# A change to a kernel

A Trainium2 kernel in raw Bass. Each change is traced through the code before it is run; then its result is given, and at the end why.

## The inputs

From the reference program:

~~~python
D_MODEL = 2048
BATCH = 1
SEQ = 256
DEPTH = 1
DIFF_HEADS = 8
DIFF_D = 64
NSA_HEADS = 8
NSA_KV = 2
NSA_GROUP = NSA_HEADS // NSA_KV
NSA_DK = 128
NSA_DV = 128
CMP_LEN = 32
CMP_STRIDE = 16
CMP_HIDDEN = 256
SLC_LEN = 64
SLC_TOPK = 16
WINDOW = 512
N_BUCKETS = 32
MAX_DISTANCE = 128
D_FF = 5632
CONV_W = 3
Q_BLOCK = 128
EPS = 1e-6
NEG = -1e30
FORCE = 1e30
TINY = 1e-30
DIFF_QK = DIFF_HEADS * 2 * DIFF_D
DIFF_V = DIFF_HEADS * 2 * DIFF_D
NSA_Q = NSA_HEADS * NSA_DK
NSA_K = NSA_KV * NSA_DK
NSA_V = NSA_KV * NSA_DV
N_GATES = NSA_HEADS * 3
SPLIT_SIZES = (DIFF_QK, DIFF_QK, DIFF_V, NSA_Q, NSA_K, NSA_V, NSA_K, NSA_V, NSA_K, NSA_V, N_GATES)
IN_COLS = 2 * DIFF_QK + DIFF_V + NSA_Q + 3 * (NSA_K + NSA_V) + N_GATES
MIX_WIDTH = DIFF_HEADS * 2 * DIFF_D + NSA_HEADS * NSA_DV
ATTN_WIDTH = D_MODEL // 2
HEAD_DIM = 64
N_Q_HEADS = ATTN_WIDTH // HEAD_DIM
N_KV_HEADS = 2
GROUP = N_Q_HEADS // N_KV_HEADS
KV_WIDTH = N_KV_HEADS * HEAD_DIM
WINDOW_2 = 128
BLOCK = 128
def setup_inputs(seed=0):
    out = dict(first_inputs(seed))
    for name, value in second_inputs(seed + 1).items():
        if name != "x":
            out[name + "_2"] = value
    return out
def setup_inputs(seed=0):
    import zlib
    import numpy as np
    out = dict(_drawn_inputs(seed))
    spreads = {}
    factors = {'lambda_q2': 8.0,
     'cmp_pos_k': 8.0,
     'conv_b': 5.884,
     'rnn_lb_logits_2': 8.0,
     'rnn_norm_gain_2': 3.908}
    for name, (base, spread) in spreads.items():
        noise = np.random.default_rng([zlib.crc32(name.encode()), seed]).standard_normal(out[name].shape)
        drawn = base * np.exp(spread * noise) if base else spread * noise
        out[name] = __import__('jax').numpy.asarray(drawn.astype(out[name].dtype))
    for name, factor in factors.items():
        out[name] = (out[name] * factor).astype(out[name].dtype)
    return out
~~~

## The kernel

This version passes the check below. Parts that the changes do not touch are left out, as marked.

~~~python
import math
import numpy as np
import concourse.bass as bass
from concourse import mybir
from contextlib import ExitStack
F32 = mybir.dt.float32
F32R = mybir.dt.float32r
I32 = mybir.dt.int32
ALU = mybir.AluOpType
ACT = mybir.ActivationFunctionType
AX = mybir.AxisListType
P = 128
D = 2048
S = 256
TT = S // P
KC = D // P
# ... lines 17 to 43 left out
NW = 512
TC = TILE // NW
FW = 256
FC = TILE // FW
# ... lines 48 to 51 left out
IN2_BLOCKS += [("tok", C_IR, NW), ("tok", C_IR + NW, NW), ("tok", C_GR, NW), ("tok", C_GR + NW, NW)]
# ... lines 53 to 63 left out
IN1_BLOCKS += [("feat", C_NQ + 256 * i, 256) for i in range(1, 4)] + [("tok", C_DV, NW)]
for _i in range(4):
    IN1_BLOCKS += [("feat", C_DQ + 256 * _i, 256), ("feat", C_DK + 256 * _i, 256)]
IN1_BLOCKS += [("tok", C_DV + NW, NW)]
# ... lines 68 to 86 left out
LAST = slice(3 * NW, 4 * NW)
LAST_BANK = {"out1": 6, "down1b": 6, "out2": 2, "down2b": 6}
TURN_BANK = {"n2": (2, 3, 4, 5, 6, 7, 2, 3), "n3": (2, 3, 4, 5, 6, 7, 2, 3), "n4": (4, 5, 6, 7, 2, 3, 4, 5)}
# ... lines 90 to 102 left out
class Gemm:
    def __init__(self, kind, first, blocks, tiles, acc=0, turned=0):
        self.kind, self.first, self.blocks, self.tiles, self.acc = kind, first, blocks, tiles, acc
        self.turned = turned
# ... lines 107 to 158 left out
def build(nc, w, out, scratch, roots):
# ... lines 160 to 162 left out
    def ev(name):
        if name not in sems:
            sems[name] = ctx.enter_context(nc.semaphore(name))
        return sems[name]
    with ctx:
# ... lines 168 to 189 left out
        actT = sb("actT", [P, KC, 2 * S], F32R, here)
# ... lines 191 to 234 left out
        sig_g = sb("sig_g", [P, TT, NW], F32, mixer2)
# ... lines 236 to 252 left out
        def spans_of(e, first=0, heads=HR):
            n = (HR * S) >> e
            at = slice(n // HR * first, n // HR * (first + heads))
# ... lines 256 to 261 left out
        both = ExitStack()
# ... lines 263 to 269 left out
        PS = ctx.enter_context(nc.psum_tensor("PS", [P, 8, 512], F32))
# ... lines 271 to 275 left out
        GAIN = {"n1": 0, "n2": 16, "n3": 32, "n4": 48, "attn": 64, "subln": 72, "rnn": 73, "one": 74}
        C_LB = 76
        def gain_of(turn, c):
            if turn == "mix1":
                at = GAIN["subln"] if c < HD else GAIN["one"]
            elif turn == "mix2":
                at = GAIN["attn"] + c if c < 8 else GAIN["rnn"]
            else:
                at = GAIN[turn] + c
            return cols[:, at:at + 1]
        def src_of(turn, t, c):
            if turn == "mix1":
                return DV[:, t, c * P:(c + 1) * P]
            if turn == "mix2":
# ... lines 290 to 297 left out
        def width(name, b):
            return NW
        def used(n):
            return n + SPLITS
        def tok_order(eng, name, tile, take, before, defer, extra, ahead, beside=None):
# ... lines 303 to 333 left out
        def place(name, i, b):
            if i is None:
                return b * NW, b, b % 2, width(name, b)
            return i * (2 * NW) + b * NW, i * 2 + b, b, NW
        def span(start, size):
            return slice(start, start + size) if isinstance(start, int) else bass.ds(start, size)
# ... lines 340 to 364 left out
        def in1_tok_dst(k):
            return (VS[:, :, :], VWG[:, :, :], DV[:, :, 0:NW], DV[:, :, NW:2 * NW])[IN1_TOK[k]]
# ... lines 367 to 377 left out
        def tok_dst(k):
            return (KV[:, :, :], IR[:, :, 0:NW], IR[:, :, NW:2 * NW], GR[:, :, 0:NW], GR[:, :, NW:2 * NW])[TOK_NO[k]]
        block = ctx.enter_context(nc.Block())
        @block.sync
        def _(sp):
# ... lines 383 to 414 left out
            for n in range(REGION1_TILES):
                if n < IN1_TILES:
                    k, j = in1_block(n)
                    kind, col, wd = IN1_BLOCKS[k]
                    chunks = TC if kind == "tok" else FC
                    src = w["w_in"][0][chunks * j * P:chunks * (j + 1) * P, col:col + wd]
                else:
                    b, q = out1_tile(n)
                    chunks, wd, row = TC, NW, (TC * q + 8) % KC
                    src = w["w_out"][0][row * P:(row + TC) * P, b * NW:(b + 1) * NW]
                tile_in(n % STAGES, n, src.rearrange("(c p) n -> p c n", p=P),
                        stage[:, n % STAGES, 0:chunks * wd].rearrange("p (c n) -> p c n", c=chunks))
# ... lines 427 to 430 left out
            for n in range(IN2_TILES):
                k, j = in2_block(n)
                kind, col, wd = IN2_BLOCKS[k]
                chunks = TC if kind == "tok" else FC
                src = w["w_in_2"][0][chunks * j * P:chunks * (j + 1) * P, col:col + wd]
                tile_in(n % STAGES, G["in2"].first + n, src.rearrange("(c p) n -> p c n", p=P),
                        stage[:, n % STAGES, 0:chunks * wd].rearrange("p (c n) -> p c n", c=chunks))
# ... lines 438 to 442 left out
            for k in range(PIECES):
                sp.wait_ge(ev("resid"), 3 * PIECES + k + 1)
                t, at = (0, slice(1024 * k, 1024 * k + 1024)) if k < 2 else (1, slice(512 * (k - 2), 512 * (k - 1)))
# ... lines 446 to 549 left out
        def _(act):
# ... lines 551 to 568 left out
            def passage(name, nxt, turn, nth):
# ... lines 570 to 576 left out
                split_turned(turn, range(0, 8), TURN_BANK[turn])
                if nxt == "in2":
                    first_tile(nxt, 4)
                split_turned(turn, range(8, KC), TURN_BANK[turn])
                squares_of_x(nth, (1,))
            def tok(name, dst, before=None, defer=False, beside=None):
                g = G[name]
                junk = PS[:, 4 * (1 - g.turned):4 * (1 - g.turned) + 4, :]
                def tile(i, b, j, n):
                    s = b * g.tiles + j
                    wd = TC * (width(name, b) if i is None else NW)
# ... lines 588 to 591 left out
                def take(i, b):
# ... lines 593 to 604 left out
                    for t in range(TT):
                        last = nc.scalar.activation(dst[:, t, span(col, wd)], PS[:, 4 * g.turned + 2 * bank + t, 0:wd], ACT.Copy)
# ... lines 607 to 612 left out
            def squares_of_x(n, pieces):
                for k in pieces:
# ... lines 615 to 617 left out
                    half_ = slice(at * 1024, (at + 1) * 1024)
# ... lines 619 to 626 left out
            def split_turned(turn, chunks=range(KC), banks=range(8)):
                for c in chunks:
                    act.wait_ge(ev("turned_" + turn), c // 2 + 1)
                    nc.scalar.activation(actT[:, c, 0:S], PS[:, banks[c // 2], (c % 2) * S:(c % 2 + 1) * S], ACT.Copy,
                                         scale=gain_of(turn, c)).then_inc(ev("acthi_" + turn), 1)
            def feat(name, conv, before=None, beside=None):
# ... lines 633 to 641 left out
                def low_sums(i, s):
                    act.wait_ge(ev("tile_used"), used(i * FT + (g.first + FT)))
                    nc.scalar.activation(lowsum, PS[:, 4 * (s ^ g.turned):4 * (s ^ g.turned) + 4, S:2 * S], ACT.Copy).then_inc(ev("low_out"), 1)
# ... lines 645 to 696 left out
            split_turned("n1", range(8))
            for j in range(AHEAD):
                act.wait_ge(ev(f"landed{j}"), 16)
                nc.scalar.activation(whi[:, j, :], stage[:, j, :], ACT.Copy).then_inc(ev("hi_done"), 1)
                if j < 2:
                    split_turned("n1", range(8 + 4 * j, 12 + 4 * j))
# ... lines 703 to 766 left out
            def branch_high(i):
                act.wait_ge(ev("tile_used"), used(IN1_FIRST[-1] + i + 1))
                for h in (2 * i, 2 * i + 1):
                    act.wait_ge(ev("branch_sum"), h + 1)
                    nc.scalar.activation(actT[:, h, 0:S], branch_out[:, h, :], ACT.Copy).then_inc(ev("acthi_mix1"), 1)
            def diff_high(p):
                act.wait_ge(ev("tile_used"), used(IN1_FIRST[-1] + 4 + p + 1))
                act.wait_ge(ev("turned_mix1"), p + 1)
                for c in (2 * p, 2 * p + 1):
                    nc.scalar.activation(actT[:, HN + c, 0:S], PS[:, DIFF_BANK[p], c % 2 * S:(c % 2 + 1) * S], ACT.Copy,
                                         scale=gain_of("mix1", c)).then_inc(ev("acthi_mix1"), 1)
            def out1_squares(b, end):
# ... lines 779 to 781 left out
                for t in range(TT):
                    last = nc.scalar.activation(work[:, t * NW:(t + 1) * NW], PS[:, 2 * (b % 2) + 4 * (b // 2) + t, :], ACT.Square,
# ... lines 784 to 832 left out
            passage("out1", "up1a", "n2", 1)
# ... lines 834 to 837 left out
            passage("down1b", "in2", "n3", 2)
# ... lines 839 to 852 left out
            def sigmoids(g):
# ... lines 854 to 856 left out
                hs = slice(4 * g, 4 * g + 4)
# ... lines 858 to 860 left out
            def gate_sigmoid(g):
# ... lines 862 to 866 left out
                nc.scalar.activation(sig_g[:, :, :], GR[:, :, g * NW:(g + 1) * NW], ACT.Sigmoid).then_inc(ev("sig_g"), 1)
# ... lines 868 to 884 left out
            def blocks_out():
                act.wait_ge(ev("level_out"), 5)
                for q in range(P // NARROW):
                    at = slice(q * NARROW, (q + 1) * NARROW)
# ... lines 889 to 913 left out
            for n in range(FIRST["in2"], IN2_TILES + AHEAD):
# ... lines 915 to 941 left out
                if n in (89, 90):
                    split_turned("mix2", range(6 * (n - 89), 6 * (n - 88)), MIX2_BANK)
# ... lines 944 to 949 left out
            def last_chunks(j):
                if j == 2:
                    split_turned("mix2", range(12, KC), MIX2_BANK)
            tok("out2", "squares", beside=last_chunks)
            passage("out2", "up2a", "n4", 3)
# ... lines 955 to 961 left out
        def _(dve):
            def first_tile(name, j):
                dve.wait_ge(ev("hi_done"), G[name].first + j + 1)
                wd = in2_width(j) if name == "in2" else TILE
                nc.vector.tensor_tensor(wlo[:, j % SPLITS, 0:wd], stage[:, j, 0:wd], whi[:, j % SPLITS, 0:wd].bitcast(F32), ALU.subtract)\
                    .then_inc(ev("lo_done"), 1)
            def tok(name, add, before=None, extra=None, beside=None):
                g = G[name]
                def tile(i, b, j, n):
                    s = b * g.tiles + j
                    wd = TC * (width(name, b) if i is None else NW)
                    dve.wait_ge(ev("hi_done"), n + 1)
                    nc.vector.tensor_tensor(wlo[:, s % SPLITS, 0:wd], stage[:, s % STAGES, 0:wd],
                                            whi[:, s % SPLITS, 0:wd].bitcast(F32), ALU.subtract).then_inc(ev("lo_done"), 1)
                def take(i, b):
                    col, nb, bank, wd = place(name, i, b)
                    if add:
                        dve.wait_ge(ev("tile_used"), used((nb + 1) * g.tiles + g.first))
                        for t in range(TT):
                            last = nc.vector.tensor_tensor(yacc[:, t, span(col, wd)], PS[:, 4 * g.turned + 2 * bank + t, 0:wd],
# ... lines 982 to 991 left out
            def feat(name, conv, before=None, beside=None):
                g = G[name]
                gT = gT1 if conv else gT2
                def tiles(i, js):
                    for j in js:
                        dve.wait_ge(ev("hi_done"), i * FT + (g.first + j + 1))
                        nc.vector.tensor_tensor(wlo[:, j % SPLITS, :], stage[:, j, :], whi[:, j % SPLITS, :].bitcast(F32),
                                                ALU.subtract).then_inc(ev("lo_done"), 1)
                        if beside is not None and isinstance(i, int) and i == 0:
                            beside(j - 4)
                def join(i, s):
                    dve.wait_ge(ev("low_out"), i + (g.acc + 1))
                    to = pre[:, :, 2:2 + S] if conv else lowsum
                    nc.vector.tensor_tensor(to, PS[:, 4 * (s ^ g.turned):4 * (s ^ g.turned) + 4, 0:S], lowsum, ALU.add).then_inc(ev("pre_done"), 1)
# ... lines 1006 to 1027 left out
                        dve.wait_ge(ev("pre_scaled"), i + (g.acc + 1))
                        nc.vector.scalar_tensor_tensor(post[:, :, :], lowsum, 0.0, lowsum, ALU.max, ALU.mult)\
                            .then_inc(ev("prod"), 1)
                def low_parts(i):
                    k = 2 if conv else 4
                    dve.wait_ge(ev("g_hi"), i + (g.acc + 1))
                    nc.vector.tensor_tensor(gT[:, span(i * k, k), S:2 * S], post[:, 0:k, :],
                                            gT[:, span(i * k, k), 0:S].bitcast(F32), ALU.subtract).then_inc(ev("g_lo"), 1)
                def one(i, s, prev):
                    tiles(i, () if prev is None and before is None else (0, 1, 2, 3))
                    if prev is None and before is not None:
                        before()
                    if prev is not None:
                        join(prev, 1 - s)
                    tiles(i, (4,))
                    if prev is not None and conv:
                        taps(prev)
                    tiles(i, (5,))
                    if prev is not None:
                        product(prev)
                    tiles(i, (6,))
                    if prev is not None:
                        low_parts(prev)
                    tiles(i, (7,))
                one(0, 0, None)
                one(1, 1, 0)
                with dve.Fori(1, g.blocks // 2) as r:
                    one(r * 2, 0, r * 2 - 1)
                    one(r * 2 + 1, 1, r * 2)
                def tail(part):
                    if part == 0:
                        join(g.blocks - 1, 1)
                    if part == 1 and conv:
                        taps(g.blocks - 1)
                    if part == 2:
                        product(g.blocks - 1)
                        low_parts(g.blocks - 1)
                return tail
            def mean_square(k, src, dst, count, ready, n):
                dve.wait_ge(ev(ready), n)
                nc.vector.tensor_scalar(dst, src, 1.0 / count, EPS, ALU.mult, ALU.add).then_inc(ev("var"), 1)
            def root_of_x(k, n):
                dve.wait_ge(ev("ssq"), k)
                me(nc.vector.tensor_reduce(small[:, 0:2], parts[:, :, 4:6], AX.X, ALU.add))
                nc.vector.tensor_scalar(small[:, 2:4], small[:, 0:2], 1.0 / D, EPS, ALU.mult, ALU.add).then_inc(ev("var"), 1)
            def root_beside(name, k, n):
                def beside_tiles(j):
                    if j == 1:
                        root_of_x(k, n)
                return beside_tiles
            def split_turned(turn, chunks=range(KC), banks=range(8)):
                for c in chunks:
                    dve.wait_ge(ev("acthi_" + turn), c // 2 * 2 + 2)
# ... lines 1081 to 1086 stand in the diff
                me(nc.vector.tensor_scalar(small[:, 22:24], small[:, 22:24], 1.0 / D, EPS, ALU.mult, ALU.add))
            def last_part(name, add, t, nxt=None):
                g, n = G[name], NORMED[name]
                psum = PS[:, LAST_BANK[name] + t, :]
                if add:
                    if t == 0:
                        dve.wait_ge(ev("half_tile"), n + 1)
                    else:
                        dve.wait_ge(ev("tile_used"), used(g.first + g.blocks * g.tiles))
                    nc.vector.tensor_tensor(yacc[:, t, LAST], psum, yacc[:, t, LAST], ALU.add).then_inc(ev("acc_free"), 1)
                    if nxt is not None:
                        first_tile(nxt, 1)
                dve.wait_ge(ev("part"), 5 * n + 4 + t)
                nc.vector.scalar_tensor_tensor(small[:, 2 + t:3 + t], parts[:, t, 3:4], 1.0 / D, small[:, 22 + t:23 + t],
                                               ALU.mult, ALU.add).then_inc(ev("var"), 1)
                weighed = nc.vector.tensor_tensor(yacc[:, t, LAST], yacc[:, t, LAST] if add else psum, grow[:, LAST], ALU.mult)
                if add:
                    me(weighed)
                else:
                    weighed.then_inc(ev("acc_free"), 1)
                    dve.wait_ge(ev("acc_free"), g.acc + 6 + t)
                if add and nxt is not None:
                    first_tile(nxt, 2)
                dve.wait_ge(ev("rstd"), {0: 4, 1: 7, 2: 13, 3: 16}[n] + t)
            def residual(name, t, at):
                nc.vector.scalar_tensor_tensor(x[:, t, at], yacc[:, t, at], small[:, 4 + t:5 + t], x[:, t, at],
                                               ALU.mult, ALU.add).then_inc(ev("resid"), 1)
            def passage(name, add, nxt, turn):
                dve.wait_ge(ev("grow_in"), 16 * (NORMED[name] + 1))
                first_parts(name)
                last_part(name, add, 0)
                residual(name, 0, slice(0, 1024))
                first_tile(nxt, 0)
                if not add:
# ... lines 1121 to 1129 stand in the diff
                    split_turned(turn, range(8, 12), TURN_BANK[turn])
                    first_tile(nxt, 4)
                else:
                    first_tile(nxt, 2)
                    split_turned(turn, range(8, 12), TURN_BANK[turn])
                    first_tile(nxt, 3)
                split_turned(turn, range(12, KC), TURN_BANK[turn])
            def me(ins):
                then(dve, "dve", ins)
            def nothing():
                pass
            dve.sem_inc(ev("lo_done"), STAGES)
            dve.sem_inc(ev("acc_free"), 2)
            dve.sem_inc(ev("pre_done"), 2)
            dve.sem_inc(ev("g_lo"), 1)
            dve.wait_ge(ev("urow_mm"), 1)
            nc.vector.memset(urow[:, S:SK], NEG).then_inc(ev("urow"), 1)
            nc.vector.tensor_copy(urow[:, 0:S], PS[0:16, 5, 0:S]).then_inc(ev("urow"), 1)
            dve.wait_ge(ev("vecs_mm"), 1)
            me(nc.vector.tensor_copy(cols[:, 0:74], PS[:, 7, 0:74]))
            me(nc.vector.tensor_scalar(cols[:, 72:73], cols[:, 72:73], 1.0 - LAM_INIT, None, ALU.mult))
            nc.vector.memset(cols[:, 74:75], 1.0).then_inc(ev("gains"), 1)
            split_turned("n1", range(8))
            for j in range(AHEAD):
                dve.wait_ge(ev("hi_done"), j + 1)
                nc.vector.tensor_tensor(wlo[:, j, :], stage[:, j, :], whi[:, j, :].bitcast(F32), ALU.subtract).then_inc(ev("lo_done"), 1)
                if j < 2:
                    split_turned("n1", range(8 + 4 * j, 12 + 4 * j))
            def other_vectors():
                dve.wait_ge(ev("more_vecs_mm"), 1)
                me(nc.vector.tensor_copy(cols[:, C_LB:C_LB + 16], PS[:, 7, 74:90]))
                nc.vector.tensor_copy(convT[:, :, :], PS[:, 6, :].rearrange("p (j f) -> p j f", j=4)[:, :, 0:88])
                nc.vector.tensor_copy(posT[:, :, :], PS[:, 7, 128:192].rearrange("p (v l) -> p v l", v=2)).then_inc(ev("cols"), 1)
            def lambdas():
                dve.wait_ge(ev("lam_in"), 64)
                dve.wait_ge(ev("cols"), 1)
                me(nc.vector.tensor_tensor(lamv[:, 0:2, :], lamv[:, 0:2, :], lamv[:, 2:4, :], ALU.mult))
                me(nc.vector.tensor_tensor(lbs[:, 32:40], cols[:, C_LB:C_LB + 8], cols[:, C_LB + 8:C_LB + 16], ALU.max))
                nc.vector.tensor_tensor(lbs[:, 0:8], cols[:, C_LB:C_LB + 8], lbs[:, 32:40], ALU.subtract)
                nc.vector.tensor_tensor(lbs[:, 8:16], cols[:, C_LB + 8:C_LB + 16], lbs[:, 32:40], ALU.subtract)
                nc.vector.tensor_reduce(small[:, 8:10], lamv[:, 0:2, :], AX.X, ALU.add).then_inc(ev("lam_dot"), 1)
            def lambdas_done():
                dve.wait_ge(ev("early_exp"), 1)
                me(nc.vector.tensor_tensor(small[:, 12:13], small[:, 11:12], small[:, 10:11], ALU.subtract))
                me(nc.vector.tensor_scalar(small[:, 12:13], small[:, 12:13], LAM_INIT, None, ALU.subtract))
                me(nc.vector.tensor_tensor(lbs[:, 32:40], lbs[:, 16:24], lbs[:, 24:32], ALU.add))
                me(nc.vector.reciprocal(lbs[:, 32:40], lbs[:, 32:40]))
                me(nc.vector.tensor_tensor(lbs[:, 32:40], lbs[:, 16:24], lbs[:, 32:40], ALU.mult))
                me(nc.vector.tensor_scalar(lbs[:, 40:48], lbs[:, 32:40], -1.0, 1.0, ALU.mult, ALU.add))
            def root_diagonal():
                dve.wait_ge(ev("rstd"), 1)
                dve.wait_ge(ev("ident_in"), 16)
                for t in range(TT):
# ... lines 1183 to 1262 left out
            def diff_low(p):
                dve.wait_ge(ev("acthi_mix1"), HN + 2 * p + 2)
                for c in (2 * p, 2 * p + 1):
                    nc.vector.scalar_tensor_tensor(actT[:, HN + c, S:2 * S], PS[:, DIFF_BANK[p], c % 2 * S:(c % 2 + 1) * S],
                                                   gain_of("mix1", c), actT[:, HN + c, 0:S].bitcast(F32),
                                                   ALU.mult, ALU.subtract).then_inc(ev("actlo_mix1"), 1)
# ... lines 1269 to 1282 left out
            def compressed_scores():
# ... lines 1284 to 1296 left out
                nc.vector.tensor_tensor(flat_p, flat_p, wide(0), ALU.subtract).then_inc(ev("cmp_shift"), 1)
# ... lines 1298 to 1309 left out
            def branch_low(i):
                dve.wait_ge(ev("acthi_mix1"), 2 * i + 2)
                for h in (2 * i, 2 * i + 1):
                    nc.vector.tensor_tensor(actT[:, h, S:2 * S], branch_out[:, h, :], actT[:, h, 0:S].bitcast(F32), ALU.subtract)\
                        .then_inc(ev("actlo_mix1"), 1)
            def out1_weighed(b):
                dve.wait_ge(ev("grow_in"), 16)
                dve.wait_ge(ev("part"), b + 1)
                for t in range(TT):
                    last = nc.vector.tensor_tensor(yacc[:, t, b * NW:(b + 1) * NW], PS[:, 2 * (b % 2) + 4 * (b // 2) + t, :],
                                                   grow[:, b * NW:(b + 1) * NW], ALU.mult)
                last.then_inc(ev("acc_free"), 1)
            for n in range(AHEAD, REGION1_TILES):
                wd = region1_width(n)
                dve.wait_ge(ev("hi_done"), n + 1)
                nc.vector.tensor_tensor(wlo[:, n % SPLITS, 0:wd], stage[:, n % STAGES, 0:wd],
                                        whi[:, n % SPLITS, 0:wd].bitcast(F32), ALU.subtract).then_inc(ev("lo_done"), 1)
# ... lines 1327 to 1379 left out
            passage("out1", False, "up1a", "n2")
# ... lines 1381 to 1386 left out
            passage("down1b", True, "in2", "n3")
# ... lines 1388 to 1405 left out
            def forgets(g):
                hs = slice(4 * g, 4 * g + 4)
# ... lines 1408 to 1415 left out
            def keys(g):
                hs = slice(4 * g, 4 * g + 4)
# ... lines 1418 to 1485 left out
            def gate_silu(g):
                gr = GR[:, :, g * NW:(g + 1) * NW]
# ... lines 1488 to 1497 left out
            for n in range(FIRST["in2"], IN2_TILES + AHEAD):
                wd = in2_width(n)
                dve.wait_ge(ev("hi_done"), G["in2"].first + n + 1)
                nc.vector.tensor_tensor(wlo[:, n % SPLITS, 0:wd], stage[:, n % STAGES, 0:wd],
                                        whi[:, n % SPLITS, 0:wd].bitcast(F32), ALU.subtract).then_inc(ev("lo_done"), 1)
# ... lines 1503 to 1542 left out
                if n in (89, 90):
                    split_turned("mix2", range(6 * (n - 89), 6 * (n - 88)), MIX2_BANK)
# ... lines 1545 to 1547 left out
            gate_silu(1)
            def last_chunks(j):
                if j == 2:
                    split_turned("mix2", range(12, KC), MIX2_BANK)
            gated(1)
            tok("out2", False, beside=last_chunks)
            passage("out2", False, "up2a", "n4")
            last_up = feat("up2a", False, beside=root_beside("out2", 5, 12))
            tok("down2a", False, before=last_up)
            last_up = feat("up2b", False, before=nothing)
            dve.wait_ge(ev("acc_free"), 2 + G["down2b"].acc)
            tok("down2b", True, before=last_up)
            first_parts("down2b")
            for t in range(TT):
                last_part("down2b", True, t)
                for at in (slice(0, 1024), slice(1024, 2048)) if t == 0 else [slice(512 * q, 512 * q + 512) for q in range(4)]:
                    residual("down2b", t, at)
        @block.tensor
        def _(pe):
            def chunk(o, lhs, k, s, c, t, ends):
                h, l = whi[:, s, c * NW:(c + 1) * NW], wlo[:, s, c * NW:(c + 1) * NW]
                ah, al = lhs[:, k, t * P:(t + 1) * P], lhs[:, k, S + t * P:S + (t + 1) * P]
                nc.tensor.matmul(o, ah, h, start=k == 0, stop=False)
                nc.tensor.matmul(o, ah, l, start=False, stop=False)
                return nc.tensor.matmul(o, al, h, start=False, stop=ends and c == TC - 1)
            def held_tiles(name, lhs, base):
                T = G[name].tiles
                for t in range(TT):
                    for j in range(T - HELD, T):
                        if t == 0:
                            pe.wait_ge(ev("lo_done"), base + (j + 1 + STAGES))
                        for c in range(TC):
                            last = chunk(PS[:, LAST_BANK[name] + t, :], lhs, TC * j + c, (base + j) % SPLITS, c, t, j == T - 1)
                        if t == 1:
                            last.then_inc(ev("tile_used"), 1)
                    if t == 0:
                        last.then_inc(ev("half_tile"), 1)
            def turn_chunks(turn, cs, t=0):
                for c in cs:
                    o = PS[:, TURN_BANK[turn][c // 2], c % 2 * S:c % 2 * S + S]
                    at = slice(c * P, (c + 1) * P)
                    last = nc.tensor.transpose(o[:, t * P:(t + 1) * P], x[:, t, at], ident[:, :])
                    if t == 1 and c % 2:
                        last.then_inc(ev("turned_" + turn), 1)
            def passage(name, turn):
                n = NORMED[name]
                pe.wait_ge(ev("resid"), PIECES * n + 2)
                turn_chunks(turn, range(0, 10))
                if name == "down1b":
                    for _ in range(2):
                        turn_chunks(turn, range(0, 10))
                pe.wait_ge(ev("resid"), PIECES * n + 3)
                turn_chunks(turn, range(0, 4), t=1)
# ... lines 1601 to 1606 stand in the diff
                n = {"n2": 0, "n3": 1, "n4": 2}[turn]
                pe.wait_ge(ev("actlo_" + turn), 4)
                turn_chunks(turn, range(12, KC))
                pe.wait_ge(ev("resid"), PIECES * n + 6)
                turn_chunks(turn, range(12, KC), t=1)
            def tok(name, lhs, up=None, turned=None, extra=None, between=None):
                g, pairs = G[name], PAIRS[name]
                T = g.tiles
                def one(i, b, base):
                    _, nb, bank, wd = place(name, i, b)
                    pe.wait_ge(ev("acc_free"), nb + (g.acc + 1))
                    ends = name in NORMED and i is None and b == g.blocks - 1
                    for j in range(T - HELD if ends else T):
                        if between is not None and b == 0:
                            between(j)
                        if turned is not None and b == 0:
                            pe.wait_ge(ev("actlo_" + turned), max(4, TC * (j + 1)))
                        if up is not None and b == 0 and j == T - (2 if up.startswith("up2") else 1):
                            pe.wait_ge(ev("g_lo"), 1 + G[up].acc + G[up].blocks)
                        s = (b * T + j) % SPLITS
                        pe.wait_ge(ev("lo_done"), base + (j + 1 + STAGES))
                        for c in range(TC):
                            for t in range(TT):
                                last = chunk(PS[:, 4 * g.turned + 2 * bank + t, 0:wd], lhs, TC * j + c, s, c, t, j == T - 1)
                        last.then_inc(ev("tile_used"), 1)
                    if ends:
                        held_tiles(name, lhs, base)
                if up is not None:
                    pe.wait_ge(ev("pre_done"), 1 + G[up].acc + G[up].blocks)
                    pe.wait_ge(ev("g_lo"), G[up].acc + G[up].blocks)
                if between is not None:
                    pairs = 0
                elif name in NORMED and pairs:
                    pairs -= 1
                if pairs:
                    with pe.Fori(0, pairs) as i:
                        for b in range(2):
                            one(i, b, i * (2 * T) + (g.first + b * T))
                for b in range(2 * pairs, g.blocks):
                    if extra is not None:
                        extra(b)
                    one(None, b, g.first + b * T)
            def feat(name, down=None, turned=None):
                g = G[name]
                def one(i, s):
                    new = turned is not None and isinstance(i, int) and i == 0
                    pe.wait_ge(ev("pre_done"), i + (g.acc + 1))
                    if s == 1 and down is not None:
                        pe.wait_ge(ev("acc_free"), 2 + G[down].acc + G[down].blocks)
                    for j in range(FT):
                        if new and j == 1:
                            last_chunks(turned)
# ... lines 1659 to 1664 stand in the diff
                                o = PS[:, 4 * (s ^ g.turned) + 2 * (j // (FT // 2)) + f, :]
                                at = slice(c * FW + f * P, c * FW + (f + 1) * P)
                                nc.tensor.matmul(o, whi[:, j % SPLITS, at], actT[:, k, :], start=k == 0, stop=False)
                            for f in range(2):
                                o = PS[:, 4 * (s ^ g.turned) + 2 * (j // (FT // 2)) + f, :]
                                at = slice(c * FW + f * P, c * FW + (f + 1) * P)
                                last = nc.tensor.matmul(o[:, S:2 * S], wlo[:, j % SPLITS, at], actT[:, k, 0:S],
                                                        start=False, stop=k == KC - 1)
                        last.then_inc(ev("tile_used"), 1)
                if turned is not None:
                    one(0, 0)
                    one(1, 1)
                with pe.Fori(1 if turned is not None else 0, g.blocks // 2) as r:
                    for s in range(2):
                        one(r * 2 + s, s)
            def turn(name, ready, n):
                for c in range(KC):
                    if name == "n1" and c == 10:
                        pe.wait_ge(ev("urow"), 2)
                    if name == "n1" and c == 14:
                        pe.wait_ge(ev("gains"), 1)
                    for t in range(TT):
                        at = (c % 2) * S + t * P
                        last = nc.tensor.transpose(PS[:, c // 2, at:at + P], src_of(name, t, c), ident[:, :])
                    if c % 2:
                        last.then_inc(ev("turned_" + name), 1)
            pe.sem_inc(ev("tile_used"), SPLITS)
            pe.wait_ge(ev("tab_in"), 32)
            nc.tensor.matmul(PS[0:16, 5, 0:SK], tab, hot, start=True, stop=True).then_inc(ev("urow_mm"), 1)
            pe.wait_ge(ev("ident_in"), 16)
            pe.wait_ge(ev("vecs_in"), 16 * 7)
            nc.tensor.transpose(PS[:, 7, 0:74], vecs[0:74, 0, :], ident[0:74, 0:74]).then_inc(ev("vecs_mm"), 1)
            pe.wait_ge(ev("x_in"), 32)
            turn("n1", "x_in", 32)
            def other_vectors():
                pe.wait_ge(ev("actlo_n1"), KC)
                pe.wait_ge(ev("more_vecs_in"), 16 * 7)
                nc.tensor.transpose(PS[:, 7, 0:90], vecs[0:90, 0, :], ident[0:90, 0:90])
                nc.tensor.transpose(PS[:, 7, 128:192], vecs[0:64, 1, :], ident[0:64, 0:64])
                for j in range(4):
                    last = nc.tensor.transpose(PS[:, 6, j * P:j * P + 88], vecs[0:88, 2 + j, :], ident[0:88, 0:88])
                last.then_inc(ev("more_vecs_mm"), 1)
            def root_row_made():
                pe.wait_ge(ev("diag"), TT)
                pe.wait_ge(ev("constants_set"), 2)
                for t in range(TT):
                    last = nc.tensor.matmul(PS[:, 4, t * P:(t + 1) * P], ones[:, :], rootd[:, t, :], start=True, stop=True)
                last.then_inc(ev("row_mm"), 1)
            def in1_tile(n):
                k, j = in1_block(n)
                kind, _, wd = IN1_BLOCKS[k]
                bank, s = 2 * (k % 2), n % SPLITS
                if k == 0:
# ... lines 1718 to 1724 left out
                if kind == "feat":
                    for c in range(FC):
                        at_k = FC * j + c
                        for f in range(2):
                            o, at = PS[:, bank + f, :], slice(c * FW + f * P, c * FW + (f + 1) * P)
                            nc.tensor.matmul(o, whi[:, s, at], actT[:, at_k, :], start=at_k == 0, stop=False)
                        for f in range(2):
                            o, at = PS[:, bank + f, :], slice(c * FW + f * P, c * FW + (f + 1) * P)
                            last = nc.tensor.matmul(o[:, S:2 * S], wlo[:, s, at], actT[:, at_k, 0:S], start=False, stop=at_k == KC - 1)
# ... lines 1734 to 1736 left out
            def tok_tile(bank, s, wd, first):
                for c in range(TC):
                    at_k = first + c
                    h, l = whi[:, s, c * wd:(c + 1) * wd], wlo[:, s, c * wd:(c + 1) * wd]
                    for t in range(TT):
                        o = PS[:, bank + t, 0:wd]
                        ah, al = actT[:, at_k, t * P:(t + 1) * P], actT[:, at_k, S + t * P:S + (t + 1) * P]
# ... lines 1744 to 1747 left out
            def out1_here(n):
# ... lines 1749 to 1762 left out
                tok_tile(2 * (b % 2) + 4 * (b // 2), n % SPLITS, NW, TC * q).then_inc(ev("tile_used"), 1)
# ... lines 1764 to 1813 left out
            def compressed_values(h):
# ... lines 1815 to 1817 left out
                rows = slice(32 * (h % 4), 32 * (h % 4) + NC)
# ... lines 1819 to 1848 left out
            def diff_scores(r):
# ... lines 1850 to 1855 left out
                for first, end, keys in ((0, P, P), (P, S, S)):
                    for m in range(2):
                        rows = slice(64 * m, 64 * m + 64)
# ... lines 1859 to 1898 left out
            for n in range(REGION1_TILES - HELD):
                for r in DIFF_OUT.get(n, ()):
                    diff_values(r)
                if n - 6 in BRANCH_AT:
                    branch_values(BRANCH_AT[n - 6])
                if n in DIFF_TURN:
                    diff_turn(DIFF_TURN[n])
                if n - 4 in BRANCH_AT:
                    branch_turn(BRANCH_AT[n - 4])
                if n in BRANCH_AT:
                    branch_scores(BRANCH_AT[n])
                if n in DIFF_AT:
                    diff_scores(DIFF_AT[n])
                for j in CMP_AT.get(n, ()):
                    compress_tile(j)
                if n == 6:
                    other_vectors()
                if n == 9:
                    root_row_made()
                if n == 50:
                    hidden()
                if n == 52:
                    compressed_keys()
                if n == 54:
                    compressed_logits()
                if n == 56:
                    logits_turn()
                if n in (61, 63):
                    compressed_turn(n // 63)
                if n in CMP_OUT:
                    compressed_values(CMP_OUT[n])
                if n in (95, 105):
                    diff_chunks(n // 105)
                if n < IN1_TILES:
                    in1_tile(n)
                else:
                    out1_here(n)
            held_tiles("out1", actT, REGION1_TILES - 8)
            passage("out1", "n2")
            feat("up1a", turned="n2")
            tok("down1a", gT1, "up1a")
            feat("up1b", "down1a")
            tok("down1b", gT1, "up1b")
            passage("down1b", "n3")
            def in2_tile(n):
                k, j = in2_block(n)
                kind, _, wd = IN2_BLOCKS[k]
                banks, s = IN2_BANKS[k], n % SPLITS
                if j == 0 and k == 14:
                    pe.wait_ge(ev("in2_join"), FEAT_NO[12] + 1)
                elif j == 0 and k > 14:
                    pe.wait_ge(ev("in2_tok"), 2 * TOK_NO[k - 2] + 2)
                elif k < 14 and j == 0 and k >= 2:
                    if k - 2 in FEAT_NO:
# ... lines 1953 to 1958 stand in the diff
                    pe.wait_ge(ev("actlo_n3"), TC * (j + 1))
                pe.wait_ge(ev("lo_done"), G["in2"].first + n + 1 + STAGES)
                if kind == "feat":
                    for c in range(FC):
                        at_k = FC * j + c
                        for f in range(2):
                            o, at = PS[:, banks[f], :], slice(c * FW + f * P, c * FW + (f + 1) * P)
                            nc.tensor.matmul(o, whi[:, s, at], actT[:, at_k, :], start=at_k == 0, stop=False)
                        for f in range(2):
                            o, at = PS[:, banks[f], :], slice(c * FW + f * P, c * FW + (f + 1) * P)
                            last = nc.tensor.matmul(o[:, S:2 * S], wlo[:, s, at], actT[:, at_k, 0:S], start=False, stop=at_k == KC - 1)
                else:
                    for t in range(TT):
                        if t == 1 and j == 0 and k >= 14:
                            pe.wait_ge(ev("in2_tok"), 2 * TOK_NO[k - 1] + 1)
                        for c in range(TC):
                            at_k = TC * j + c
                            h, l = whi[:, s, c * wd:(c + 1) * wd], wlo[:, s, c * wd:(c + 1) * wd]
                            o = PS[:, banks[t], 0:wd]
                            ah, al = actT[:, at_k, t * P:(t + 1) * P], actT[:, at_k, S + t * P:S + (t + 1) * P]
                            nc.tensor.matmul(o, ah, h, start=at_k == 0, stop=False)
                            nc.tensor.matmul(o, ah, l, start=False, stop=False)
                            last = nc.tensor.matmul(o, al, h, start=False, stop=at_k == KC - 1)
                        if t == 0 and j == 7 and k >= 13:
                            last.then_inc(ev("first_half"), 1)
                last.then_inc(ev("tile_used"), 1)
            def key_turn():
                pe.wait_ge(ev("kdup"), 1)
                pe.wait_ge(ev("actlo_n3"), KC)
                for v in range(NKV):
                    for t in range(TT):
                        last = nc.tensor.transpose(PS[:, 4, v * S + t * P:v * S + (t + 1) * P],
                                                   kdup[:, t, v, :, :].rearrange("p u d -> p (u d)"), ident[:, :])
                last.then_inc(ev("kd_mm"), 1)
            def window_pair(p):
                pe.wait_ge(ev("in2_feat"), p // 2 + 1)
                if p == 0:
                    pe.wait_ge(ev("kd_out"), 1)
                else:
                    pe.wait_ge(ev("max2"), 2 * p)
                for first, last, keys in ((0, P, P), (P, S, S)):
                    for u in range(2):
                        rows = slice(64 * u, 64 * u + 64)
                        done = nc.tensor.matmul(PS[:, 4 + 2 * u, first:first + keys], QAT[rows, p, first:last],
                                                KD[rows, 2 * p // (HA // NKV), 0:keys], start=True, stop=True)
                        if first:
                            done.then_inc(ev("log_mm2"), 1)
            def window_turns(p):
                pe.wait_ge(ev("exp2"), 2 * p + 2)
                if p:
                    pe.wait_ge(ev("o_out2"), 2 * p)
                for u in range(2):
                    for b in range(3):
                        last = nc.tensor.transpose(PS[:, 5 + 2 * u, b * P:(b + 1) * P], scores2[:, u, b * P:(b + 1) * P], ident[:, :])
# ... lines 2013 to 2023 left out
            def level(e):
# ... lines 2025 to 2033 left out
                if e == 0:
                    for r in range(HR * TT):
                        for q in range(P // NARROW):
                            at = slice(r % TT * P + q * NARROW, r % TT * P + (q + 1) * NARROW)
# ... lines 2038 to 2050 left out
                elif e == 6:
                    for r in range(HR * TT):
                        h, at = r // TT, r % TT * P
                        rows = slice(r % TT * WIDE, (r % TT + 1) * WIDE)
# ... lines 2055 to 2062 left out
            def square(bank, keys, queries):
                for r in range(HR * TT):
                    for q in range(P // NARROW):
                        at = slice(r % TT * P + q * NARROW, r % TT * P + (q + 1) * NARROW)
# ... lines 2067 to 2069 left out
            def values(g):
# ... lines 2071 to 2074 left out
                for r in range(8 * g, 8 * g + 8):
                    h, t = r // TT, r % TT
                    v, o = slice(h * P, (h + 1) * P), PS[:, 6 - 2 * g + r % 8 // 4, r % 4 * P:(r % 4 + 1) * P]
# ... lines 2078 to 2115 left out
            tok("out2", actT, turned="mix2", between=last_turned)
            passage("out2", "n4")
            feat("up2a", turned="n4")
# ... lines 2119 to 2144 left out
~~~

## The check

Each version is built for the chip and then run in the instruction-level simulator with its race detector on. The run must end, and the outputs must be finite and agree with the reference within bounds. A version can fail by a data race, a semaphore race, a deadlock, NaN or inf, wrong values, a read of memory that it has not written, or a refusal by the build. The simulator fills memory that was never written with NaN and refuses most reads of bytes that still belong to an earlier tile. The race detector takes semaphore waits and drains, with what follows from them, as order. Queue order serves between TensorE's matmuls and transposes, except in the row-tile case below; on another engine it does not order a compute instruction's write after an earlier compute instruction's read, whatever the distance. It also counts as data races, when nothing orders them, two engines on one PSUM bank and 32-partition quadrant, reads included; two matmuls from different row tiles of one tiling mode into one bank and quadrant; and two Pool instructions in which different Q7 cores both read or both write the same 16 partitions, the cores being counted from each operand's start partition. A wait on an engine's compute instruction covers its earlier compute instructions. Most reads of SBUF or PSUM bytes last written under another tensor's name are refused, padding included.

## Change 1, to the kernel above

~~~diff
--- before.py
+++ after.py
@@ -1081,6 +1081,12 @@
                     nc.vector.scalar_tensor_tensor(actT[:, c, S:2 * S], PS[:, banks[c // 2], (c % 2) * S:(c % 2 + 1) * S],
                                                    gain_of(turn, c), actT[:, c, 0:S].bitcast(F32),
                                                    ALU.mult, ALU.subtract).then_inc(ev("actlo_" + turn), 1)
+            def split_each(turn, chunks):
+                for c in chunks:
+                    dve.wait_ge(ev("acthi_" + turn), c + 1)
+                    nc.vector.scalar_tensor_tensor(actT[:, c, S:2 * S], PS[:, TURN_BANK[turn][c // 2], (c % 2) * S:(c % 2 + 1) * S],
+                                                   gain_of(turn, c), actT[:, c, 0:S].bitcast(F32),
+                                                   ALU.mult, ALU.subtract).then_inc(ev("actlo_" + turn), 1)
             def first_parts(name):
                 dve.wait_ge(ev("part"), 5 * NORMED[name] + 3)
                 me(nc.vector.tensor_reduce(small[:, 22:24], parts[:, :, 0:3], AX.X, ALU.add))
@@ -1121,9 +1127,11 @@
                     first_tile(nxt, 1)
                 residual(name, 0, slice(1024, D))
                 last_part(name, add, 1, nxt)
-                for q in range(3):
+                for q in range(2):
                     residual(name, 1, slice(q * NW, (q + 1) * NW))
-                split_turned(turn, range(0, 8), TURN_BANK[turn])
+                split_each(turn, (0, 1))
+                residual(name, 1, slice(2 * NW, 3 * NW))
+                split_each(turn, range(2, 8))
                 residual(name, 1, LAST)
                 if nxt == "in2":
                     first_tile(nxt, 3)
@@ -1601,6 +1609,8 @@
                 turn_chunks(turn, range(10, 12))
                 pe.wait_ge(ev("resid"), PIECES * n + 4)
                 turn_chunks(turn, range(4, 8), t=1)
+            def third_chunks(turn):
+                n = {"n2": 0, "n3": 1, "n4": 2}[turn]
                 pe.wait_ge(ev("resid"), PIECES * n + 5)
                 turn_chunks(turn, range(8, 12), t=1)
             def last_chunks(turn):
@@ -1659,6 +1669,8 @@
                         pe.wait_ge(ev("lo_done"), i * FT + (g.first + j + 1 + STAGES))
                         for c in range(FC):
                             k = j % (FT // 2) * FC + c
+                            if new and k == 2:
+                                third_chunks(turned)
                             if new and j < FT // 2:
                                 pe.wait_ge(ev("actlo_" + turned), k + 1)
                             for f in range(2):
@@ -1953,6 +1965,8 @@
                         pe.wait_ge(ev("in2_join"), FEAT_NO[k - 2] + 1)
                     else:
                         pe.wait_ge(ev("in2_tok"), 2 * TOK_NO[k - 2] + 2)
+                if k == 0 and j == 1:
+                    third_chunks("n3")
                 if k == 0 and j == 2:
                     last_chunks("n3")
                 if k == 0:
~~~

### Trace

1. The hunks in order.
- DVE gains `split_each(turn, chunks)`. It waits `acthi_<turn>` >= c+1, reads `PS[:, TURN_BANK[turn][c // 2], ...]` and `actT[:, c, 0:S]`, writes `actT[:, c, S:2*S]`, and increments `actlo_<turn>`.
- DVE `passage`: two residual pieces of t=1, then `split_each` on chunks 0 and 1, then the third piece, then `split_each` on chunks 2 to 7, in place of three pieces and `split_turned` on 0 to 7.
- PE `passage`: the `resid` wait of 6n+5 and the t=1 transposes of chunks 8 to 11 move into `third_chunks`.
- PE `feat`: `third_chunks(turned)` runs at k == 2 of a new first block.
- PE `in2_tile`: `third_chunks("n3")` runs at k=0, j=1.

2. Constants. KC = 2048/128 = 16, S = 256, NW = 512. In `feat`, k = j % (FT // 2) * FC + c must cover 16 chunks. With tiles (7,) as the last, FT is 8, so FC is 4, TILE is 1024 and TC is 2. The residual pieces of one passage are 2 for t=0 and 4 for t=1, so PIECES is 6.

3. Could the moved piece hang the first chunks? DVE completes pieces 1, 2, 3 and 4 before the first `split_each`. PE at 6n+2 writes t=0 of chunks 0 to 9. At 6n+3 it writes t=1 of chunks 0 to 3, which raises `turned_` to 2. At 6n+4 it writes t=1 of chunks 4 to 7, which raises it to 4. ACT `split_turned(turn, range(0, 8), ...)` needs `turned_` 1 for chunks 0 and 1 and 4 for chunks 6 and 7. None of these needs piece 5, so this side runs, as far as the printed lines show. The lines of ACT's `passage` before its split are left out.

4. Could `third_chunks` hang in `feat`? In block 0, tile 0, PE waits `lo_done` for tile 0, which DVE's `first_tile(nxt, 0)` supplies before the splits. k=0 waits `actlo_` 1 and k=1 waits 2; both come from `split_each(turn, (0, 1))`. At k=2 PE waits `resid` 6n+5. DVE issues that piece directly after chunks 0 and 1, with no wait on PE's k=2. Then t=1 of chunks 8 to 11 raises `turned_` to 6, and ACT's chunks 8 to 11 follow. DVE's later `split_turned(turn, range(8, 12), ...)` waits `acthi_` 10 and 12, which depend only on that. At j=1 `last_chunks` waits `actlo_` 4, then `resid` 6n+6, which DVE gives after chunk 7. No cycle appears.

5. The same for `in2_tile`. For k=0, j=0 the wait is `actlo_n3` >= TC*1 = 2, met by chunks 0 and 1. At j=1 `third_chunks("n3")` waits piece 5 and then `actlo_n3` >= 4. At j=2 `last_chunks` runs as before. Chunks 8 to 11 are consumed by tiles 4 and 5 in a tok block. Which kind block 0 is stands in lines left out, but the TC*(j+1) count fits tok.

6. Do transposes between open accumulation groups clear their bits? The Trainium skill's PSUM page says a `first_mm` write clears the whole 2 KiB bank in the quadrants written. For n2, chunks 8 to 11 go to `TURN_BANK` entries 4 and 5, banks 6 and 7; for n3 also 6 and 7; for n4 banks 2 and 3. Block 0 of `feat` with j < 4 writes 4*(0 ^ turned)+f, which is bank 0 or 1 if `turned` is 0. The value of `turned` is in lines left out. The passing code already puts chunks 8 to 15 across banks 2, 3, 6 and 7 (n2), and `last_chunks` at j=1 writes banks 2 and 3 while the group is open. For n4 `last_chunks` writes banks 4 and 5, so a group in 4 and 5 would already be cleared. Banks 0 and 1 therefore hold the group and are disjoint from the moved chunks. Banks of block 0 of in2 are in unseen lines.

7. Now the new wait. The old DVE routine has `dve.wait_ge(ev("acthi_" + turn), c // 2 * 2 + 2)`. Two chunks share a bank, at columns (c % 2) * 256. By hand: c=0 waits 2, c=1 waits 2, c=2 waits 4, c=6 waits 8. So ACT has finished both reads of a bank before DVE touches it. The new line is `dve.wait_ge(ev("acthi_" + turn), c + 1)`: c=0 waits 1, c=1 waits 2, c=2 waits 3, c=4 waits 5, c=6 waits 7, c=7 waits 8. The odd chunks keep the old count; the even ones drop by one.

8. What may ACT be doing when `acthi_n2` is 1? Its loop is `act.wait_ge(ev("turned_" + turn), c // 2 + 1)` and then the activation from `PS[:, banks[c // 2], ...]`. For c=1 it again waits `turned_n2` >= 1, already met, and reads bank 2, columns 256 to 511, all 128 partitions. DVE for c=0 reads bank 2, columns 0 to 255, all 128 partitions. Is there any edge between these two? ACT's chunk 1 waits on nothing DVE does after chunk 0's split. DVE's chunk 0 waits only for ACT's chunk 0. The wait of 2 comes before DVE's chunk 1, after the access in question.

9. Could the residual work in front supply an edge? `residual(name, 1, ...)` waits on nothing from ACT, and the `rstd` wait in `last_part` precedes PE's t=1 transposes of those chunks, so it cannot cover ACT's chunk 1 read. The intervening third piece before c=2 adds no wait either. For c=2, DVE reads bank 3 while ACT's chunk 3 may read bank 3. For c=6 in n2, bank 5 meets the same with chunk 7. For n4 the banks are 4, 5, 6 and 7. Each pair stays open.

10. Do two reads matter? The PSUM page says that two engines reading one bank and quadrant collide even at disjoint columns, with wrong data for the readers, and the check counts reads included. The actT side is clean: chunk c's high half is complete at `acthi_` c+1, and DVE writes only its own low half.

11. Weighing. The hang suspicions and the group-clearing suspicion close on the visible lines. The unordered ACT and DVE reads of one bank stand for every even chunk of 0 to 7 in each of three passages, beginning with chunk 0 in n2, and no wait orders them on any schedule. The forecast is a data race by PSUM bank conflict, first met in the passage after out1.

Verdict before the run: it fails with a data race (chance of passing: 4 in 100).

### Result

The version failed with a data race.

~~~text
PsumBankConflict: PSUM bank conflict (core 0): DVE READ(PS) and the earlier Activation READ(PS) both use PSUM bank 2, partitions 0-31, and nothing orders them: the earlier instruction is Activation instruction #326 and engine DVE is only synchronized with Activation instructions through #325.
Prior Instruction I-2664 : ACT Activation wait:S[turned_n2]>=1 out=[dt.float32r@actT_set+512:[[8192, 128], [1, 256]]] in=[dt.float32@PS_set+1280:[[4096, 128], [1, 256]], 0, dt.float32@cols_set+17:[[96, 128], [1, 1]], 0] func=ActivationFunctionType.Copy  update:S[acthi_n2]++1
Current Instruction I-6109 : DVE TensorScalarPtr wait:S[acthi_n2]>=1 out=[dt.float32r@actT_set+256:[[8192, 128], [1, 256]]] in=[dt.float32@PS_set+1024:[[4096, 128], [1, 256]], dt.float32@cols_set+16:[[96, 128], [1, 1]], dt.float32@actT_set:[[8192, 128], [1, 256]]] op0=AluOpType.mult reverse0=False op1=AluOpType.subtract reverse1=False apply_transpose=False is_tensor_scalar_addr=False is_scalar_tensor_tensor=True is_tensor_tensor_scan=False negate_second_output=False  update:S[actlo_n2]++1
~~~

## Trying a fix

Steps 7 and 8 found this fault. The message's DVE instruction is chunk 0 in `split_each`, waiting `acthi_n2` >= 1 and reading PSUM bank 2; Activation #326 is chunk 1's read, while DVE is synchronized only through #325. The count must cover both chunks of a bank: `c // 2 * 2 + 2`.

~~~diff
--- before.py
+++ after.py
@@ -1084,5 +1084,5 @@
             def split_each(turn, chunks):
                 for c in chunks:
-                    dve.wait_ge(ev("acthi_" + turn), c + 1)
+                    dve.wait_ge(ev("acthi_" + turn), c // 2 * 2 + 2)
                     nc.vector.scalar_tensor_tensor(actT[:, c, S:2 * S], PS[:, TURN_BANK[turn][c // 2], (c % 2) * S:(c % 2 + 1) * S],
                                                    gain_of(turn, c), actT[:, c, 0:S].bitcast(F32),
~~~

Chunk 0 now waits for 2 and chunk 6 for 8, so both ACT reads of each bank precede DVE's reads in all three passages. Chunks 0 and 1 need only `turned_` 1, so the third residual piece is still reachable before k == 2. The remaining risk is a second fault hidden by the first, in the moved transposes: an in2 or `feat` group sharing a bank, or PE meeting a reader in left-out lines. Chance of passing: 85 in 100.

The patched version stopped with an error in the simulator.

~~~text
RuntimeError: I-15661: start=True matmul into PS clears the has_written bits of its PSUM bank on partitions 0-127 while an accumulation group is still open there (no stop=True yet): that group's next start=False matmul would overwrite its partial sums instead of accumulating
~~~

### A second try, on top of the first

The bank conflict is no longer reported, so the first cause likely held; a second fault of the change now shows. The message names I-15661 but no bank or line. In `feat`, `k = j % (FT // 2) * FC + c` restarts at `j == 4`. With `FT` 8 and `FC` 4, `k` is 2 at j=0, c=2 and again at j=4, c=2, and `new` is true at both. The added `if new and k == 2` therefore calls `third_chunks` twice. For n4 the second call transposes chunks 8 to 11 into banks 2 and 3, where block 0 has opened its groups for j >= 4, since step 6 puts the earlier ones in banks 0 and 1. For n2 the repeat goes to banks 6 and 7 and only adds increments of `turned_n2`. The call must be tied to tile 0; `in2_tile` already tests its own `j`.

~~~diff
--- before.py
+++ after.py
@@ -1670,5 +1670,5 @@
                         for c in range(FC):
                             k = j % (FT // 2) * FC + c
-                            if new and k == 2:
+                            if new and j == 0 and k == 2:
                                 third_chunks(turned)
                             if new and j < FT // 2:
~~~

In `feat`, `third_chunks` now runs once per turn, in tile 0, while only banks 0 and 1 hold open groups; the moved chunks use banks 6 and 7, or 2 and 3 for n4. The counts of `turned_n2` and `turned_n4` return to 8. No wait is added, and ACT's waits on these counts need at most 8, so no deadlock should arise. What remains is a race or group in left-out lines that the early stop hid. Chance of passing: 90 in 100.

The patched version passed the check.

The run confirms that the two edits together pass; the patched version was not run on a chip. Each edit cures its fault. Given up is only the one-chunk start of even chunks; the moved residual piece and transposes stay. For n2 the second call did not add increments "only": it also rewrote t=1 of chunks 8 to 11. That banks 0 and 1 hold the first groups rests on step 6 and a left-out `turned`, and so does the naming of n4 as the turn whose second call met an open group; the message names no bank.

## Why change 1 failed

The rule that decides the first fault is in the Trainium skill's PSUM page and in the check: two engines on one bank and quadrant collide, reads included, even at disjoint columns. Before the change, `split_turned` protected these lines with its wait of `c // 2 * 2 + 2`. The page measured ScalarE-read with VectorE-read raising the error and mostly returning wrong data, so a chip is exposed to both whenever the two reads overlap in time.

The second fault has its own rule from the same page: a `first_mm` write clears the bits of its whole bank in the quadrants written, so an open group's next matmul overwrites its partial sum. Before the change these transposes stood in PE's `passage`, ahead of `feat`, and ran once. On a chip the second call for n4 would also overwrite part of the sums themselves, likely giving wrong values with no error.

The trace in hindsight. Steps 7 and 8 decided it, with the right banks and counts, and the first message confirms them.

Step 6 stops short: "Banks 0 and 1 therefore hold the group and are disjoint from the moved chunks" holds for the call at j=0 only, and the step overlooks the second call at j=4. Step 11's "the group-clearing suspicion close on the visible lines" falls with it. The second run showed this fault once the first was gone, and the patched version lacks it.

Step 2 inferred FT and TC, and steps 3, 5 and 6 leaned on left-out lines (ACT's `passage`, block 0's kind, `turned`). The patched version keeps the moved piece 5 and passes, which supports the no-hang finding of steps 3 to 5.

To carry over. When a wait is relaxed to one chunk, check whether two chunks share a PSUM bank and quadrant, since the other engine may still be accessing the other chunk there. When a call is hooked to a wrapped index such as k, count how often the condition holds.
